# A change to a kernel

A Trainium2 kernel in Tile. Each change is traced through the code before it is run; then its result is given, and at the end why.

## The inputs

From the reference program:

~~~python
D_MODEL = 1024
BATCH = 1
SEQ = 512
DEPTH = 1
D_RNN = D_MODEL // 2
N_RNN_BLOCKS = 8
RNN_BLOCK = D_RNN // N_RNN_BLOCKS
CONV_WIDTH = 4
CONV_LEFT = 2
LRU_C = 8.0
N_ATTN_HEADS = 8
HEAD_DIM = 64
D_ATTN = N_ATTN_HEADS * HEAD_DIM
DILATED_PATTERNS = ((128, 1), (512, 4), (2048, 16))
Q_BLOCK = 128
N_BUCKETS = 32
MAX_DISTANCE = 1024
D_MIX = D_RNN + D_ATTN
D_IN = 2 * D_RNN + 3 * D_ATTN
D_FF = 4 * D_MODEL
EPS = 1e-6
NEG_INF = -1e30
kernel_name = "hybrid_rglru_dilated_attn_block"
_drawn_inputs = setup_inputs
def setup_inputs(seed: int = 0) -> dict:
    key = jax.random.key(seed)
    ks = jax.random.split(key, 24)
    f32 = jnp.float32
    def nrm(k, shape, s):
        return jax.random.normal(k, shape, f32) * s
    def gain(k, shape):
        return 1.0 + 0.02 * jax.random.normal(k, shape, f32)
    def lam(k):
        u = jax.random.uniform(k, (DEPTH, D_RNN), f32, minval=0.9, maxval=0.999)
        s = u ** (1.0 / LRU_C)
        return jnp.log(s) - jnp.log1p(-s)
    return {
        "x": jax.random.normal(ks[0], (BATCH, SEQ, D_MODEL), f32),
        "attn_norm_g": gain(ks[1], (DEPTH, D_MODEL)),
        "w_in": nrm(ks[2], (DEPTH, D_MODEL, D_IN), D_MODEL ** -0.5),
        "conv_w": nrm(ks[3], (DEPTH, CONV_WIDTH, D_RNN), CONV_WIDTH ** -0.5),
        "conv_b": nrm(ks[4], (DEPTH, D_RNN), 0.01),
        "lru_wa_fwd": nrm(ks[5], (DEPTH, N_RNN_BLOCKS, RNN_BLOCK, RNN_BLOCK), RNN_BLOCK ** -0.5),
        "lru_ba_fwd": nrm(ks[6], (DEPTH, D_RNN), 0.01),
        "lru_wx_fwd": nrm(ks[7], (DEPTH, N_RNN_BLOCKS, RNN_BLOCK, RNN_BLOCK), RNN_BLOCK ** -0.5),
        "lru_bx_fwd": nrm(ks[8], (DEPTH, D_RNN), 0.01),
        "lru_lam_fwd": lam(ks[9]),
        "lru_wa_bwd": nrm(ks[10], (DEPTH, N_RNN_BLOCKS, RNN_BLOCK, RNN_BLOCK), RNN_BLOCK ** -0.5),
        "lru_ba_bwd": nrm(ks[11], (DEPTH, D_RNN), 0.01),
        "lru_wx_bwd": nrm(ks[12], (DEPTH, N_RNN_BLOCKS, RNN_BLOCK, RNN_BLOCK), RNN_BLOCK ** -0.5),
        "lru_bx_bwd": nrm(ks[13], (DEPTH, D_RNN), 0.01),
        "lru_lam_bwd": lam(ks[14]),
        "rel_bias": nrm(ks[15], (N_BUCKETS, N_ATTN_HEADS), 0.5),
        "norm_rnn_g": gain(ks[16], (DEPTH, D_RNN)),
        "norm_attn_g": gain(ks[17], (DEPTH, D_ATTN)),
        "w_out": nrm(ks[18], (DEPTH, D_MIX, D_MODEL), D_MIX ** -0.5),
        "mlp_norm_g": gain(ks[19], (DEPTH, D_MODEL)),
        "w_up": nrm(ks[20], (DEPTH, D_MODEL, D_FF), D_MODEL ** -0.5),
        "w_down": nrm(ks[21], (DEPTH, D_FF, D_MODEL), D_FF ** -0.5),
        "final_norm_g": gain(ks[22], (D_MODEL,)),
    }
def setup_inputs(seed=0):
    import zlib
    import numpy as np
    out = dict(_drawn_inputs(seed))
    spreads = {}
    factors = {'lru_ba_fwd': 41.056,
     'lru_bx_fwd': 31.713,
     'lru_ba_bwd': 41.651,
     'lru_bx_bwd': 30.773,
     'norm_rnn_g': 74.933,
     'norm_attn_g': 79.315,
     'mlp_norm_g': 14.172,
     'final_norm_g': 22.615}
    for name, (base, spread) in spreads.items():
        noise = np.random.default_rng([zlib.crc32(name.encode()), seed]).standard_normal(out[name].shape)
        drawn = base * np.exp(spread * noise) if base else spread * noise
        out[name] = __import__('jax').numpy.asarray(drawn.astype(out[name].dtype))
    for name, factor in factors.items():
        out[name] = (out[name] * factor).astype(out[name].dtype)
    return out
~~~

## The kernel

This version passes the check below. Parts that the changes do not touch are left out, as marked.

~~~python
import math
from collections import deque
from contextlib import ExitStack
import numpy as np
import concourse.bass as bass
import concourse.tile as tile
from concourse import mybir
from concourse._compat import with_exitstack
from concourse.masks import make_identity
FT = mybir.dt.float32
FR = mybir.dt.float32r
AF = mybir.ActivationFunctionType
OP = mybir.AluOpType
P = 128
S = 512
D = 1024
KD = D // P
NH = 8
DH = 64
NBUCK = 32
# ... lines 21 to 29 left out
HF = NF // 2
NQ = HF // 4
# ... lines 32 to 48 left out
OSEQ = ("11", "21", "s2", "s3", "s4", "s1", "22")
RSEQ = ("11", "s2", "s3", "s4", "s1", "21", "22")
# ... lines 51 to 56 left out
NW = 3 * P
CW = 2 * P
def bias_onehot():
# ... lines 60 to 64 left out
        half = window // (2 * dil)
# ... lines 66 to 74 left out
    oh = np.zeros((NBUCK + 1, NW + CW), np.float32)
    oh[NBUCK, :] = NEG
    idx = np.arange(rel.size)
    keep = (m > 0) & ((np.abs(rel) <= NEAR) == (idx < NW))
    oh[bucket[keep], idx[keep]] = 1.0
    oh[NBUCK, idx[keep]] = np.log(m[keep].astype(np.float64)).astype(np.float32)
    return bias_rows(oh)
# ... lines 82 to 85 left out
def hybrid_kernel(ctx: ExitStack, tc, xw, xn, w_in, w_v, w_out, w_up, w_dn, gates, vecs, rel, onehot, fg, out):
    nc = tc.nc
    consts = ctx.enter_context(tc.tile_pool(name="consts", bufs=1))
    big = ctx.enter_context(tc.tile_pool(name="big", bufs=1))
    stream = ctx.enter_context(tc.tile_pool(name="stream", bufs=3))
    work = ctx.enter_context(tc.tile_pool(name="work", bufs=1))
    dram = ctx.enter_context(tc.tile_pool(name="dram", bufs=1, space=bass.MemoryType.DRAM))
    psum = ctx.enter_context(tc.tile_pool(name="psum", bufs=1, space=bass.MemoryType.PSUM))
# ... lines 94 to 97 left out
    def g_(name, dt=FT, shape=(P, S)):
        return work.tile(list(shape), dt, name=name, tag="g", bufs=NG)
    def small(name, w):
        return work.tile([P, w], FT, name=name, tag="sm%d" % w, bufs=8)
    def ps_(name, tag):
        return psum.tile([P, S], FT, name=name, tag=tag, bufs={"pj": 4, "gs": 2, "et": 2}[tag])
# ... lines 104 to 119 left out
    pwarm = ps_("pwarm", "et")
# ... lines 121 to 123 left out
        ts, tt = nc.gpsimd.tensor_scalar, nc.gpsimd.tensor_tensor
# ... lines 125 to 135 left out
        tt(z, z, e8, op=OP.mult)
        tt(z2, z, z, op=OP.mult)
# ... lines 138 to 143 left out
        tt(pl, pl, z, op=OP.mult)
        ts(pl, pl, 2.0, None, op0=OP.mult)
        tt(sp, pl, sp, op=OP.add)
# ... lines 147 to 163 left out
    cu, cq, cd_ = {}, {}, []
    for h in range(2):
# ... lines 166 to 172 left out
        cd_.append(len(chunks))
        for a, b in (("11", "s1"), ("s2", "22"), ("s3", "21")):
            for q in range(NQ):
                chunks.extend([(h, a, q), (h, b, q)])
        chunks.extend([(h, "s4", q) for q in range(NQ)])
    C_V, C_G, C_QK, C_WO, C_WA = 4, 8, 12, 20, 27
    raws, splits = {}, {}
# ... lines 180 to 182 left out
    def source(c):
# ... lines 184 to 187 left out
        return ublock(*c[:3]) if len(c) == 4 else wblock(*c)
    def oblock(b, half=1):
        return w_out[int(half), int(b[1]) - 1, int(b[0]) - 1]
    def wblock(h, b, q):
        return w_dn[h, int(b[1]) - 1, (int(b[0]) - 1) * NQ + q]
    plain = deque(i for i, c in enumerate(chunks) if c is not None and not (isinstance(c, tuple) and c[1][0] in "st"))
    def emit_dma():
        if plain:
            i = plain.popleft()
            r = stream.tile([P, 1024], FT, name="wraw", tag="wraw", bufs=3)
            nc.sync.dma_start(r, source(chunks[i]))
            raws[i] = r
    held, swap = {}, {}
    ON_DVE = (7, 8, 9)
    BY_DMA = [C_WA + OSEQ.index(w) for w in ("s2", "s3", "s4")]
    for (h, f0, kind), i in cq.items():
        if kind == "11" and (h, f0) != (0, 4):
            swap[i], swap[i + 1] = i + 1, i
    negs = {}
    def conv_neg(i, lo):
        act(lo, raws[i], AF.Copy, scale=-1.0)
        nc.gpsimd.dma_start(lo, raws[i], accum_op=OP.add)
# ... lines 210 to 221 stand in the diff
            if i in ON_DVE:
                nc.vector.tensor_copy(hi, raws[i])
            else:
                act(hi, raws[i], AF.Copy)
    def conv_lo(i):
        if i < len(chunks):
            i = swap.get(i, i)
            r = raws.pop(i)
            if i not in BY_DMA:
                lo = stream.tile([P, 1024], FR, name="wlo", tag="wlo", bufs=4)
                nc.vector.tensor_tensor(lo, r, f(splits[i][0]), op=OP.subtract)
                splits[i] += (lo,)
            c = chunks[i]
            if isinstance(c, tuple) and c[0] in ("o", "r"):
                if c[1][0] != "s":
                    emit_dma()
                elif c == ("r", "s2"):
                    nc.gpsimd.dma_start(r, oblock("21", 0), accum_op=OP.add)
                    raws[C_WO + RSEQ.index("s4")] = r
            elif isinstance(c, tuple) and len(c) == 4:
                h, kind, f0 = c[:3]
                if kind == "t1" and cq[h, f0, "t2"] not in raws:
                    nc.gpsimd.dma_start(r, ublock(h, "22", f0), accum_op=OP.add)
                    raws[cq[h, f0, "t2"]] = r
                elif kind == "22":
                    t = raws[cq[h, f0, "t3"]]
                    nc.vector.tensor_tensor(t, t, r, op=OP.add)
                elif kind in ("t2", "21"):
                    held[kind] = r
                    if len(held) == 2:
                        t = held.pop("t2")
                        nc.vector.tensor_tensor(t, t, held.pop("21"), op=OP.add)
                        raws[cq[h, f0, "t4"]] = t
                        emit_dma()
                if kind in ("11", "22"):
                    emit_dma()
# ... lines 258 to 265 stand in the diff
        if k == 2:
            conv_hi(c + 3)
        elif k == 4:
            conv_lo(c + 3)
    def feed_q(c, k):
        if k == 1:
            conv_hi(c + 3)
        elif k == 5:
            conv_lo(c + 3)
    def mm3(o, a, b, first, last, on=False):
        nc.tensor.matmul(o, lhsT=a[0], rhs=b[0], start=bool(first), stop=False, skip_group_check=on)
        nc.tensor.matmul(o, lhsT=a[0], rhs=b[1], start=False, stop=False, skip_group_check=on)
        nc.tensor.matmul(o, lhsT=a[1], rhs=b[0], start=False, stop=bool(last), skip_group_check=on)
    gwr = {}
    def gate_load(t):
        gwr[t] = g_("gwr", shape=(P, 4 * DH))
        nc.sync.dma_start(gwr[t], gates[t])
    h_hi = big.tile([P, KD, S], FR, name="h_hi", tag="bigA")
    h_lo = big.tile([P, KD, S], FR, name="h_lo", tag="bigB")
    XW = S + 3 * P
    xwt, w3 = [], []
    for k in range(KD):
        if 4 <= k < 7:
            xwt.append(stream.tile([P, 1024], FT, name="wraw", tag="wraw", bufs=3)[:, :XW])
        else:
            xwt.append(work.tile([P, 1024], FT, name="tw", tag="tw", bufs=4)[:, :XW])
        if k < 2:
            nc.sync.dma_start(xwt[k][:, :S], xw[k][:, :S])
            nc.sync.dma_start(xwt[k][:, S:], xw[k][:, S:])
        else:
            nc.sync.dma_start(xwt[k], xw[k])
    sqx = {}
    def cvx(k):
        x, w = xwt[k][:, :S], xwt[k][:, S:]
        act(h_hi[:, k, :], x, AF.Copy, scale=vec("ag", k))
        hi, lo = g_("w3h", FR), g_("w3l", FR)
        if k == 0:
            nc.vector.tensor_copy(hi[:, :3 * P], w)
        else:
            act(hi[:, :3 * P], w, AF.Copy)
        stt(h_lo[:, k, :], x, vec("ag", k), f(h_hi)[:, k, :], op0=OP.mult, op1=OP.subtract)
        nc.vector.tensor_tensor(lo[:, :3 * P], w, f(hi)[:, :3 * P], op=OP.subtract)
        w3.append((hi, lo))
    def sq(k):
# ... lines 310 to 316 stand in the diff
    next(spc)
    for k in range(1, KD):
        cvx(k)
        sq(k)
        if k >= 2:
            addsq(k - 1)
    emit_dma()
    for t in range(4):
        gate_load(t)
    emit_dma()
    addsq(7)
    emit_dma()
    def hk(k):
        return (h_hi[:, k, :], h_lo[:, k, :])
    def wk(c, k):
        if c < 3:
            return tuple(t[:, c * P:(c + 1) * P] for t in w3[k])
        hi, lo = splits[c]
        return (hi[:, k * P:(k + 1) * P], lo[:, k * P:(k + 1) * P])
    def fan(t, c, n, w):
        base = t[:, c:c + 1]
        return bass.AP(tensor=base.tensor, offset=base.offset, ap=[base.ap[0]] + ([[1, n]] if n > 1 else []) + [[0, w]])
    def rows_of(cols, tag):
        pr = ps_("prow", tag)
        for tt in range(4):
            nc.tensor.transpose(pr[:, tt * P:(tt + 1) * P], cols(tt), ident)
        return pr
# ... lines 344 to 350 left out
    def row_tile(cols, tag):
        pr = rows_of(lambda tt: fan(cols, tt, 1, P), tag)
        r = g_("rrow")
        act(r, pr, AF.Copy)
# ... lines 355 to 357 left out
        for tt in range(4):
            nc.tensor.matmul(pc[:, tt:tt + 1], lhsT=ss[:, tt * P:(tt + 1) * P], rhs=ones[:, 0:1], start=True, stop=True)
        return pc[:, 0:4]
    pxr = {t: ps_("pxr", "pj") for t in range(3)}
    for k in range(KD):
        if k == KD - 1:
            rcol = rstd_cols(col_sums(sqx[0], "et"), D)
# ... lines 365 to 369 left out
        for t in range(3):
            mm3(pxr[t], wk(t, k), hk(k), False, k == KD - 1)
    relt = consts.tile([NB3, P], FT, name="relt")
    BCOL = (slice(0, NW), slice(NW, NW + CW))
    oht = [work.tile([NB3, S], FT, name="oht", tag="g", bufs=NG)[:, :n] for n in (NW, CW)]
    nbd = dram.tile([NH, NW + CW], FT, name="nbd")
    ohr = []
    relr = consts.tile([NB3, P], FR, name="relr")
    def bias_round(i):
# ... lines 379 to 382 left out
        t = work.tile([NB3, S], FR, name="ohr", tag="g", bufs=NG)[:, :(NW, CW)[i]]
# ... lines 384 to 387 left out
    def bias_prep():
        for i in range(2):
            n = (NW, CW)[i]
            pbz = ps_("pbias", "pj")
# ... lines 392 to 412 left out
    def conv_b(t):
        xr, c = xrt.pop(t), xc[t]
# ... lines 415 to 424 left out
    def lru_gates(t):
        pg = [ps_("pg", "pj") for _ in range(4)]
# ... lines 427 to 434 left out
    def lru_x(t):
        for m, x in ((1, xc[t]), (3, xcs.pop(t))):
# ... lines 437 to 452 left out
    def scan_ops(t):
        hs = []
        def one(d):
            def pre():
                r, ix, a = gact[t, 2 * d], gact.pop((t, 2 * d + 1)), lru_a[t, d]
# ... lines 458 to 460 left out
            def run():
                r, ix, a = gact.pop((t, 2 * d)), hs.pop(), lru_a.pop((t, d))
# ... lines 463 to 470 left out
        def pre1():
            keep = hs.pop()
# ... lines 473 to 481 left out
    def scan_ops_end(t):
        def both():
            hs, g = scanned.pop(t), gt.pop(t)
# ... lines 485 to 496 left out
        if half in ssy:
# ... lines 498 to 503 left out
    def rnn_cols():
        rc[0] = rstd_cols(col_sums(ssy[0], "et"), S)
        rc[2] = consts.tile([P, 4], FT, name="nrc0")
        nc.vector.tensor_scalar(rc[2], rc[0], -1.0, None, op0=OP.mult)
    def proj_thunks(c, tag, done):
        o = {}
        def mk(k):
            def run():
                if k == 0:
                    o["p"] = ps_("pp", tag)
                mm3(o["p"], wk(c, k), hk(k), k == 0, k == KD - 1)
                feed(c, k)
                if k == KD - 1:
                    done(o["p"])
            return run
        return [mk(k) for k in range(KD)]
# ... lines 520 to 528 left out
    pxr[3] = ps_("pxr", "pj")
    def xmm(ks):
        for k in ks:
            mm3(pxr[3], wk(3, k), hk(k), k == 0, k == KD - 1)
    for i in (3, 4, 5):
        conv_hi(i)
    for i in (3, 4, 5):
        conv_lo(i)
    xmm((0,))
    rstd = row_tile(rcol, "et")
# ... lines 539 to 566 left out
    vtag = {0: "et", 2: "gs", 3: "gs", 1: "et"}
    steps = [(k, tt) for k in range(KD) for tt in (0, 2, 3, 1)]
    for n, (k, tt) in enumerate(steps):
# ... lines 570 to 572 left out
        hi, lo = splits[c]
        sl = slice((k % 2) * S, (k % 2 + 1) * S)
        tsl = slice(tt * P, (tt + 1) * P)
        mm3(pv[tt], (h_hi[:, k, tsl], h_lo[:, k, tsl]), (hi[:, sl], lo[:, sl]), k == 0, k == KD - 1)
# ... lines 577 to 582 left out
        if n == 6:
            conv_b(3)
            conv_lo(6)
        if n == 7:
            conv_hi(7)
            conv_lo(7)
        if n in (7, 9):
            bias_round((n - 7) // 2)
        if n == 12:
            conv_hi(8)
            conv_lo(8)
# ... lines 594 to 614 left out
    gsteps = [th for t in range(4) for th in proj_thunks(C_G + t, "pj", gate_done(t))]
# ... lines 616 to 635 left out
    et, en, zs = {}, {}, {}
# ... lines 637 to 639 left out
    def att_s(p, u0):
        if u0 == 0:
            pfar[p] = [ps_("pf", "pj") for _ in range(2)]
        pnear[p] = [ps_("pn", "gs") for _ in range(2)]
        for u in (u0, u0 + 1):
            k0, k1 = keys(u)
            o = (u - u0) * 2 * P + k0 - (320 - P * u)
            for c in range(4):
                r = slice(32 * c, 32 * c + 32)
                for e in range(2):
                    q = raw[p, 0][halves[e], u * P + 32 * c:u * P + 32 * c + 32]
                    nc.tensor.matmul(pnear[p][e][r, o:o + k1 - k0], lhsT=q, rhs=raw[p, 1][halves[e], k0:k1],
                                     start=u == u0, stop=True, skip_group_check=True)
        for u in range(4) if u0 == 0 else ():
            for c in range(4):
                r = slice(32 * c, 32 * c + 32)
                for e in range(2):
                    q = raw[p, 0][halves[e], u * P + 32 * c:u * P + 32 * c + 32]
                    nc.tensor.matmul(pfar[p][e][r, u * P:(u + 1) * P], lhsT=q, rhs=raw[p, 2][halves[e], (3 - c) * P:(4 - c) * P],
                                     start=u == 0, stop=True, skip_group_check=True)
# ... lines 660 to 676 left out
    def att_e(p, u):
# ... lines 678 to 681 left out
        for e in range(2):
# ... lines 683 to 686 left out
            nc.vector.tensor_tensor_reduce(t[:, o + a:o + a + n], pnear[p][e][:, b:b + n], tws[h][0][:, a:a + n],
                                           1.0, mf.pop((h, u)), OP.add, OP.min, mn)
            v = t[:, 64:3 * P] if u == 3 else t[:, :P + a + n]
            act(v, v, AF.Exp, scale=-1.0, bias=mn, accum_out=zs[p][:, 2 * u + e:2 * u + e + 1])
        if u == 3:
            for n in range(3):
                del raw[p, n]
            del tws[2 * p], tws[2 * p + 1]
    BLOCKS = {"a": ((0, 0), (1, 1), (1, 0), (2, 1)), "b": ((2, 0), (3, 1), (0, 1), (3, 0)), "c": ((0, 2), (1, 2), (2, 2), (3, 2))}
    def att_t(h, x):
        pt = ps_("pt", "et")
        for i, (u, b) in enumerate(BLOCKS[x]):
            c = (2 if u == 3 else 0) if b == 2 else b + (u != 3)
            nc.tensor.transpose(pt[:, i * P:(i + 1) * P], en[h][u][:, c * P:(c + 1) * P], ident)
        t = g_("ett")
        act(t, pt, AF.Copy)
        et[h, x] = t
        if x == "c":
            del en[h]
    zrow, rzbs = {}, {}
    def att_z(p):
        rz = small("rz", 8)
        nc.vector.reciprocal(rz, zs.pop(p))
        rzb = g_("rzb")
        nc.vector.tensor_copy(rzb, fan(rz, 0, 8, DH))
# ... lines 712 to 718 stand in the diff
        y_add(1)
    at, osum, osp = {}, {}, {}
    tl, tr = slice(0, TH), slice(TH, S)
    osb = {}
    def o_tiles(n):
        if n not in osp:
            osp[n] = (g_("oh", FR), g_("ol", FR))
        return osp[n]
    def o_src(n, k):
        return at[k][:, tl] if n == "11" else osum[n, k]
    def o_hi(n, k):
        act(o_tiles(n)[0][:, k * TH:(k + 1) * TH], o_src(n, k), AF.Copy)
    def o_lo(n, k):
        hi, lo = osp[n]
        c = slice(k * TH, (k + 1) * TH)
        nc.vector.tensor_tensor(lo[:, c], o_src(n, k), f(hi)[:, c], op=OP.subtract)
    def o_his(n):
        act(o_tiles(n)[0], osb[n], AF.Copy)
    def o_los(n):
        nc.vector.tensor_tensor(osp[n][1], osb[n], f(osp[n][0]), op=OP.subtract)
    def o_hi2(k):
        act(o_tiles(k)[0], at[2 + k], AF.Copy)
    def o_lo2(k):
        nc.vector.tensor_tensor(osp[k][1], at[2 + k], f(osp[k][0]), op=OP.subtract)
    def o_sum(n, k):
# ... lines 744 to 747 left out
        if n == "s1":
            nc.vector.tensor_tensor(o, at[k + 2][:, tr], a[:, tr], op=OP.subtract)
        elif n == "s2":
            stt(o, a[:, tl], -1.0, osum["s1", k], op0=OP.mult, op1=OP.subtract)
        elif n == "s3":
            nc.vector.tensor_tensor(o, a[:, tl], a[:, tr], op=OP.subtract)
        else:
            stt(o, osum["s2", k], -1.0, at[k + 2][:, tl], op0=OP.mult, op1=OP.subtract)
    def o_part(w, tt, k):
        if w in ("21", "s4"):
            c = slice((w == "s4") * TH + tt * P, (w == "s4") * TH + (tt + 1) * P)
            return [t[:, c] for t in osp[k]]
        return [t[:, k * TH + tt * P:k * TH + (tt + 1) * P] for t in osp[w]]
    def att_av(p):
        pav = ps_("pav", "et" if p < 2 else "gs")
        hs = [2 * p, 2 * p + 1]
        half = [pav[halves[e], :] for e in range(2)]
        def av(o, v, x, c, first, last):
            for e, h in enumerate(hs):
                nc.tensor.matmul(o(half[e]), lhsT=v[:, h * DH:(h + 1) * DH], rhs=c(et[h, x]),
                                 start=first, stop=last, skip_group_check=True)
# ... lines 769 to 775 left out
        for h in hs:
            for x in "abc":
                del et[h, x]
# ... lines 779 to 783 left out
    def av_y(p, pav):
        y = g_("yp")
        o = cols4(y, S - 1, (-P, 4), (-1, 4), (-4, 32))
        v = [x.rearrange("p (u c a) -> p u c a", u=4, c=4) for x in (pav, zrow.pop(p))]
# ... lines 788 to 793 left out
    def q_thunks(p, is_k, tag="pj"):
        c = C_QK + 2 * p + 1 - is_k
        o = {}
        def mk(k):
            def run():
                if k == 0:
                    o["p"] = ps_("pqk", tag)
                mm3(o["p"], wk(c, k), hk(k), k == 0, k == KD - 1)
                feed_q(c, k)
                if k == KD - 1:
                    (k_evac if is_k else q_evac)(p, o["p"])
            return run
        return [mk(k) for k in range(KD)]
    x1, x1n = {}, {}
    rsb, rsp = {}, {}
    def r_sum(n):
        o = rsb[n] = g_("rsum")
        for k in range(2):
            c = slice(k * TH, (k + 1) * TH)
            a, b = yrnn[k], yrnn[k + 2]
            if n == "s1":
                nc.vector.tensor_tensor(o[:, c], b[:, tr], a[:, tr], op=OP.subtract)
            elif n == "s2":
                stt(o[:, c], a[:, tl], -1.0, rsb["s1"][:, c], op0=OP.mult, op1=OP.subtract)
            elif n == "s3":
                nc.vector.tensor_tensor(o[:, c], a[:, tl], a[:, tr], op=OP.subtract)
            else:
                stt(o[:, c], rsb["s2"][:, c], -1.0, b[:, tl], op0=OP.mult, op1=OP.subtract)
# ... lines 822 to 825 left out
    def r_hi(n):
        rsp[n] = (g_("rh", FR), g_("rl", FR))
# ... lines 828 to 832 left out
    def r_part(w, tt, k):
        if w in ("21", "s4"):
            c = (w == "s4") * TH + tt * P
# ... lines 836 to 838 left out
    OEND = {"11": (0, 0), "21": (0, 0), "s1": (1, 1), "22": (0, 1), "s2": (0, 1), "s3": (1, 1), "s4": (1, 0)}
    def wo_thunks():
        pw = {}
        def mk(j, w, tt, k):
            b = {"21": "c", "s1": "b", "22": "b"}.get(w, "a")
            new = w in ("11", "21", "s1")
            def run():
                if new and k == 0:
                    pw[b, tt] = ps_("pwr", "pj")
                o = pw[b, tt]
                hi, lo = splits[C_WO + j]
                sl = slice(k * S, (k + 1) * S)
                mm3(o, r_part(w, tt, k), (hi[:, sl], lo[:, sl]), k == 0 and new, k == 1, True)
# ... lines 852 to 854 left out
                if m == 3:
                    conv_lo(C_WO + j + 3)
# ... lines 857 to 865 left out
    def load_r(w, bs):
        t = work.tile([P, 1024], FT, name="tw", tag="tw", bufs=4)
        nc.sync.dma_start(t, oblock(bs[0], 0))
        for b in bs[1:]:
            nc.gpsimd.dma_start(t, oblock(b, 0), accum_op=OP.add)
        raws[C_WO + RSEQ.index(w)] = t
# ... lines 872 to 888 left out
    for n in (5, 3, 1):
        fillers.insert(len(fillers) - n // 2, wt.pop(0))
    fillers.append(None)
    fillers.extend(wt)
    def load_x():
        xb = big.tile([P, KD, S], FT, name="x1", tag="bigA")
# ... lines 895 to 898 left out
        sums = (("s2", ("11", "12", "22")), ("s3", ("12", "22")), ("s1", ("11", "12")))
        for i, (n, bs) in enumerate(sums):
            raws[C_WA + OSEQ.index(n)] = ws[:, i, :]
            nc.sync.dma_start(ws[:, i, :], oblock(bs[0]))
        for i, (n, bs) in enumerate(sums):
            for b in bs[1:]:
                nc.gpsimd.dma_start(ws[:, i, :], oblock(b), accum_op=OP.add)
        raws[C_WA + OSEQ.index("s4")] = ws[:, 3, :]
    def sum_s4():
        s2, s4 = [raws[C_WA + OSEQ.index(n)] for n in ("s2", "s4")]
        nc.sync.dma_start(s4, s2)
        nc.gpsimd.dma_start(s4, oblock("21"), accum_op=OP.add)
    def rnn_end(t):
        last[t]()
    def rnn_sq(t):
        y_sq(yrnn[t], 0)
    def scaled(t):
        return lambda: act(yrnn[t], yrnn[t], AF.Copy, scale=vec("yg", t))
    def end(t):
        return lambda: rnn_end(t)
    def sq_(t):
        return lambda: rnn_sq(t)
    def add():
        y_add(0)
    def op(fn, *a):
        return lambda: fn(*a)
    plan = {(0, 0, 0): [end(0)], (0, 0, 2): [sq_(0), add], (0, 1, 0): [end(1)],
            (0, 1, 1): [sq_(1)],
            (0, 2, 3): [add], (0, 3, 1): [scaled(0)], (0, 3, 4): [op(load_r, "s2", ("11", "12", "22"))],
            (1, 0, 1): [scaled(1)], (1, 0, 2): [end(2)], (1, 1, 1): [op(load_r, "s3", ("12", "22"))],
# ... lines 929 to 935 stand in the diff
    for i in range(3):
        plan.setdefault((i, 1, 0), []).append(lambda p=i + 1: k_far(p))
    def beside(*key):
        for e in plan.pop(key, ()):
            e()
    for n in range(PRE):
        fill(1)
    assert not scans
    for key, fs in (((3, 3, 0), [(o_sum, "s3", 0), (o_sum, "s3", 1), (sum_s4,)]),
                    ((3, 3, 4), [(neg_first,)]),
                    ((4, 1, 4), [(o_sum, "s1", 0), (o_sum, "s2", 0), (o_sum, "22", 0)]),
                    ((4, 2, 0), [(o_hi, "11", 0), (o_hi, "11", 1)]),
                    ((4, 2, 1), [(o_lo, "11", 0), (o_lo, "11", 1), (o_hi2, 0)]),
                    ((4, 2, 4), [(o_his, "s3"), (o_lo2, 0)]),
                    ((4, 3, 0), [(o_los, "s3"), (act, warm, epsb, AF.Sqrt)])):
        plan[key] = [op(*a) for a in fs]
    FILL = {(3, u): (1, 1, 1, 0) for u in range(4)}
# ... lines 953 to 960 stand in the diff
                    load_tw(2 * i + 2)
                    load_tw(2 * i + 3)
# ... lines 963 to 968 stand in the diff
                    late_s.append(av_y(*late_y.pop()))
            if i < 4:
                if u == 0:
                    att_f(i, 0)
                    att_f(i, 1)
                att_e(i, u)
                if u == 1:
                    att_f(i, 2)
                    att_f(i, 3)
            if u == 0 and i >= 1:
                att_z(i - 1)
            beside(i, u, 0)
            fill(FILL.get((i, u), (1, 1, 1, 1))[0])
            beside(i, u, 1)
            fill(FILL.get((i, u), (1, 1, 1, 1))[1])
            if u == (2 if i == 4 else 0) and i >= 2:
                att_y(i - 2)
            beside(i, u, 2)
            fill(FILL.get((i, u), (1, 1, 1, 1))[2])
            beside(i, u, 3)
            fill(FILL.get((i, u), (1, 1, 1, 1))[3])
            beside(i, u, 4)
            if i == 0:
                v_far(u)
            if u == 3 and 1 <= i < 4:
                att_av(i - 1)
    assert not plan
    def load_t(half, n, f0):
        t = work.tile([P, 1024], FT, name="tw", tag="tw", bufs=4)
        nc.sync.dma_start(t, ublock(half, "12", f0))
        for b in {"t1": ("11",), "t2": ("11", "22"), "t3": ()}[n]:
# ... lines 1000 to 1013 stand in the diff
        g = 2 * i + tt
        if w in ("s4", "21", "s1", "22"):
            x1n[g, n] = g_("x1n")
        stt(x1n.get((g, n), x1[g, n]), po[b][tt], (nrc if n else rc[1])[:, g:g + 1], x1[g, n], op0=OP.mult, op1=OP.add)
    def h2_t(k, tag):
        if not hb:
            hb["h"] = big.tile([P, KD, S], FR, name="h2h", tag="bigB")
            hb["l"] = big.tile([P, KD, S], FR, name="h2l", tag="bigC")
        pt = ps_("pxt", tag)
        n, j = k // 4, k % 4
        for tt in range(4):
            nc.tensor.transpose(pt[:, tt * P:(tt + 1) * P], x1n[tt, n][:, j * P:(j + 1) * P], ident)
        act(hb["h"][:, k, :], pt, AF.Copy, scale=vec("mg", k))
        hm[k] = g_("hm")
        act(hm[k], pt, AF.Copy, scale=vec("mg", k))
    def h2_l(k):
        nc.vector.tensor_tensor(hb["l"][:, k, :], hm[k], f(hb["h"])[:, k, :], op=OP.subtract)
    att_av(3)
    att_y(3)
# ... lines 1033 to 1038 stand in the diff
    fill(5)
    cs = col_sums(ssy[1], "gs")
    rc[1] = consts.tile([P, 4], FT, name="rc1")
    act(rc[1], cs, AF.Sqrt, scale=1.0 / S, bias=epsb)
    nc.vector.reciprocal(rc[1], rc[1])
    nrc = consts.tile([P, 4], FT, name="nrc")
    nc.vector.tensor_scalar(nrc, rc[1], -1.0, None, op0=OP.mult)
    o_los("s2")
    o_his("s1")
    fill(len(fillers))
    o_his("22")
    def cv(j):
        return {0: lambda: conv_hi(C_WA + j), 3: lambda: conv_lo(C_WA + j)}
# ... lines 1052 to 1063 stand in the diff
                BES[w][i]()
        if w in ("s3", "s4", "s1"):
            load_t(0, {"s3": "t1", "s4": "t2", "s1": "t3"}[w], 4)
    h2h, h2l = hb["h"], hb["l"]
    ssn = {}
    r2 = {}
    def x1_sq(tt, n):
        s = small("ssn", 1)
        scr = g_("scr")
        act(scr, x1n[tt, n], AF.Square, accum_out=s)
        ssn[tt, n] = s
        if n == 1:
            r = consts.tile([P, 1], FT, name="r2_%d" % tt)
            nc.vector.tensor_tensor(r, ssn[tt, 0], s, op=OP.add)
            nc.vector.tensor_scalar(r, r, 1.0 / D, EPS, op0=OP.mult, op1=OP.add)
            nc.vector.reciprocal(r, r)
            r2[tt] = r
    rb, opa, opsplit, opdone = {}, {}, {}, set()
    def h2k(k):
        return (h2h[:, k, :], h2l[:, k, :])
    def up_pair(q):
        p = q % (HF // 4)
# ... lines 1086 to 1089 left out
        for n in ("s1", "s2", "s3", "22"):
            opa[n, p] = g_("as")
        a11, a21, a12, a22 = rb[p, 0], rb.pop((p, 1)), rb[q, 0], rb[q, 1]
        e, s2, s3, s4 = [opa[n, p] for n in ("s1", "s2", "s3", "22")]
        def end():
            stt(s4, s2, -1.0, a12, op0=OP.mult, op1=OP.subtract)
            opdone.add(p)
        opq.append(lambda: nc.vector.tensor_tensor(e, a22, a21, op=OP.subtract))
        opq.append(lambda: stt(s2, a11, -1.0, e, op0=OP.mult, op1=OP.subtract))
        opq.append(lambda: nc.vector.tensor_tensor(s3, a11, a21, op=OP.subtract))
# ... lines 1100 to 1116 left out
    SUMS = ("t1", "t2", "t3", "22")
# ... lines 1118 to 1120 left out
    def h_sums(k):
# ... lines 1122 to 1125 left out
        a, b = hm.pop(k), hm.pop(k + 4)
        e, s2, s3, s4 = [hsum[n, m][:, c] for n in SUMS]
        nc.vector.tensor_tensor(e, b[:, right], a[:, right], op=OP.subtract)
        stt(s2, a[:, left], -1.0, e, op0=OP.mult, op1=OP.subtract)
        nc.vector.tensor_tensor(s3, a[:, left], a[:, right], op=OP.subtract)
        stt(s4, b[:, left], -1.0, s2, op0=OP.mult, op1=OP.subtract)
# ... lines 1132 to 1142 left out
    def h_hi(n, m):
        hsp[n, m] = (g_("hh", FR), g_("hl", FR))
        act(hsp[n, m][0], hsum[n, m], AF.Copy)
    def h_lo(n, m):
        nc.vector.tensor_tensor(hsp[n, m][1], hsum.pop((n, m)), f(hsp[n, m][0]), op=OP.subtract)
# ... lines 1148 to 1187 left out
    def a_parts(w, q):
        return {"11": lambda: rb[q, 0], "21": lambda: rb[q + HF // 4, 0], "s4": lambda: rb[q + HF // 4, 1]}.get(w, lambda: opa[w, q])()
    def a_hi(w, q):
        if w == "s1":
            t = work.tile([P, 1024], FR, name="tw", tag="tw", bufs=4)
            hi, lo = t[:, :S], t[:, S:]
        else:
            hi, lo = g_("ah", FR), g_("al", FR)
        act(hi, a_parts(w, q), AF.Copy)
        opsplit[w, q] = (hi, lo)
    def a_lo(w, q):
        hi, lo = opsplit[w, q]
        nc.vector.tensor_tensor(lo, a_parts(w, q), f(hi), op=OP.subtract)
        if w in ("s1", "s2", "s3", "22"):
# ... lines 1202 to 1219 left out
    def fin(tt):
        r = rfs.pop(tt)
# ... lines 1222 to 1237 left out
    def fin_right(tt, p, b):
# ... lines 1239 to 1245 left out
        o = work.tile([P, 1024], FT, name="tw", tag="tw", bufs=4)
        act(o[:, AC:], xf[tt][:, AC:], AF.Copy, scale=r)
        nc.scalar.dma_start(rows[:, AC:], o[:, AC:])
        nc.vector.tensor_scalar(o[:, :AC], xf[tt][:, :AC], r, None, op0=OP.mult)
        nc.sync.dma_start(rows[:, :AC], o[:, :AC])
    def fin_other(tt):
        fin_half(tt, 1)
        if tt == 3:
            act(sso[3, 1], sso[3, 1], AF.Identity, scale=1.0 / D, bias=epsb)
        if tt == 3:
            xf[tt] = work.tile([P, 1024], FT, name="tw", tag="tw", bufs=4)
            x = xf[tt][:, S:]
        else:
            x = xf[tt] = g_("xf")
        nc.vector.tensor_tensor(x, x1n[tt, 1], fgt[1], op=OP.mult)
    def load_s1(half, ts, qs=range(NQ)):
        for q in qs:
            t = ts[:, q, :]
            nc.sync.dma_start(t, wblock(half, "11", q))
            nc.gpsimd.dma_start(t, wblock(half, "12", q), accum_op=OP.add)
            raws[cd_[half] + 2 * q + 1] = t
    def load_s3(half, q):
# ... lines 1268 to 1273 stand in the diff
    nr2 = {}
    for half in range(2):
        c0, cd = cu.get((half, 0)), cd_[half]
        rb_done.clear()
        opdone.clear()
        seq = chunks[cd:cd + 7 * NQ]
        todo = deque((w, q) for _, w, q in seq)
        start = 0
        if half == 0:
            start = 3
            pu = [ps_("pu", "pj") for _ in range(start)]
            for k in range(KD):
                if k == 1:
                    for j in range(4, 8):
                        h2_t(j, "et" if j < 6 else "gs")
                        h2_l(j)
                for i in range(start):
                    mm3(pu[i], wk(c0 + i, k), h2k(k), k == 0, k == KD - 1)
                    if i == 0:
                        feed(c0, k)
                if k in (2, 3, 4, 5):
                    h_sums(k - 2)
# ... lines 1296 to 1301 left out
            conv_lo(c0 + 4)
# ... lines 1303 to 1305 left out
            conv_lo(c0 + 5)
            up_evac(2, pu[2])
        def scale_neg():
            nonlocal ts
            ts = big.tile([P, NQ, 1024], FT, name="ts", tag="bigA")
# ... lines 1311 to 1317 left out
        def up_tile(ff, late=()):
            p = ps_("pu", "pj")
            c = cu[half, ff]
            for k in range(KD):
                mm3(p, wk(c, k), h2k(k), k == 0, k == KD - 1)
                feed(c, k)
                if (ff, k) in late:
                    late[ff, k]()
# ... lines 1326 to 1331 left out
        def up_step(kind, f0, late):
            bank, keep = banks.setdefault(f0, {}), keeps.setdefault(f0, {})
            x = {"t1": "c", "22": "c", "21": "b"}.get(kind, "a")
            if x not in bank:
                bank[x] = ps_("pu", {"a": "pj" if (half, f0) == (1, 0) else "gs", "b": "pj", "c": "et"}[x])
            c = cq[half, f0, kind]
            hi, lo = splits[c]
            for n in range(8):
                e, k = n // 4, n % 4
                sl = slice(n * P, (n + 1) * P)
                mm3(bank[x][:, e * TH:(e + 1) * TH], (hi[:, sl], lo[:, sl]), h_part(kind, k),
# ... lines 1343 to 1346 left out
                if (f0, kind, n) in late:
                    late[f0, kind, n]()
# ... lines 1349 to 1360 left out
        def load_1(q):
            def run():
                nonlocal ts
                if half == 1 and q == 0:
                    ts = big.tile([P, NQ, 1024], FT, name="ts", tag="bigA")
                load_s1(half, ts, (q,))
            return run
        late = {}
        qs = QUADS[half]
        for f0, f1 in zip(qs, qs[1:]):
            late[f0, "t2", 0] = lambda f1=f1: load_t(half, "t1", f1)
            late[f0, "22", 0] = lambda f1=f1: load_t(half, "t3", f1)
        if half == 0:
            late.update({(4, "11", 0): split_h("t2", 0), (4, "11", 5): split_h("t2", 1), (4, "t1", 1): split_h("22", 0), (4, "t1", 6): split_h("22", 1),
# ... lines 1375 to 1377 left out
        else:
            late.update({(0, "11", 1): split_h(*HSEQ[6]), (0, "t1", 1): split_h(*HSEQ[7])})
        if half == 0:
            late[8, "t3", 4], late[12, "11", 4], late[12, "t2", 1], late[12, "t2", 7] = [load_1(q) for q in range(4)]
        else:
            late[12, "t3", 4], late[4, "11", 4], late[4, "t2", 1], late[4, "t2", 7] = [load_1(q) for q in range(4)]
        for kind, f0 in up_steps(half)[start:]:
            ready = set(opdone)
            st["step"] = st.get("step", 0) + 1
            if kind == "n":
                up_tile(f0, late)
            else:
                up_step(kind, f0, late)
# ... lines 1391 to 1397 left out
        def evac(w, tt, p):
            if w == "11":
                add(p, 0, tt, 0)
            elif w == "s1":
                add(p, 1, tt, 1)
            elif w == "s2":
# ... lines 1404 to 1406 left out
            elif w == "s3":
# ... lines 1408 to 1412 left out
        def dmm(j, dst, tt, k2, c=slice(0, S), new=False):
            _, w, q = seq[j]
            hi, lo = splits[cd + j]
            sl = slice(k2 * S + c.start, k2 * S + c.stop)
            ah, al = opsplit[w, q]
            tsl = slice(k2 * TH + tt * P, k2 * TH + (tt + 1) * P)
            mm3(dst[tt][:, c], (ah[:, tsl], al[:, tsl]), (hi[:, sl], lo[:, sl]), new or q == 0 and k2 == 0 and w in ("11", "s1", "21"), q == NQ - 1 and k2 == 1, True)
        def dfeed(j, m):
            if m == 0:
                conv_hi(cd + j + 3)
            elif m == 1:
                conv_lo(cd + j + 3)
# ... lines 1425 to 1429 left out
        dtag = {"11": "gs", "s1": "et", "21": "pj"}
        dst = {}
        assert len(todo) <= 25
        for j in range(7 * NQ):
            _, w, q = seq[j]
            if q == 0:
                if w in dtag:
                    dst[w] = [ps_("pd", dtag[w]) for _ in range(2)]
                else:
                    dst[w] = dst["s1" if w == "22" else "11"]
            if w == "s4" and half == 1:
                break
            for tt in range(2):
                for k2 in range(2):
                    dmm(j, dst[w], tt, k2)
                    dfeed(j, 2 * tt + k2)
                if q == NQ - 1:
                    evac(w, tt, dst[w][tt])
            if w == "s1":
                del opsplit[w, q]
                load_s3(half, q)
            if j in S3_AT:
                for x in S3_AT[j]:
                    sum_s3(half, x)
            if half == 0 and j == 16:
                load_t(1, "t1", 0)
            if half == 0 and j == 22:
                load_t(1, "t3", 0)
            if half == 0 and j >= HJ:
                h_load(j - HJ)
            if half == 0 and j >= HJ + 2:
                h_hi(*HSEQ[j - HJ - 2])
# ... lines 1462 to 1468 stand in the diff
        if half == 1:
            b = 6 * NQ
            for j in range(b, b + NQ):
                for k2 in range(2):
                    dmm(j, dst["s4"], 0, k2)
                    dfeed(j, 2 + k2)
                if j == b:
                    conv_hi(cd + b + 3)
                    conv_lo(cd + b + 3)
                    fin_other(2)
                if j == b + 1:
                    fin_half(0, 0)
                    fin_r(0)
                if j == b + 2:
                    fin_half(1, 0)
                    fin(0)
                    fin_r(1)
                    fin_other(3)
            evac("s4", 0, dst["s4"][0])
            fin_half(2, 0)
            fin(1)
            fin_r(2)
            fin(2)
            ks = [(j, k2) for j in range(b, b + NQ) for k2 in range(2)]
            for j, k2 in ks[:-NL]:
                dmm(j, dst["s4"], 1, k2)
            for j, k2 in ks[-NL:]:
                dmm(j, dst["s4"], 1, k2, el)
            pr = ps_("pd", "pj")
            for j, k2 in ks[-NL:]:
                dmm(j, [None, pr], 1, k2, er, (j, k2) == ks[-NL])
            bl = fin_left(3, dst["s4"][1])
            fin_right(3, pr, bl)
def kernel(**inputs):
# ... lines 1503 to 1511 left out
    xT = a["x"][0].T.reshape(KD, P, S)
    arrs["xw"] = cont(np.concatenate([xT, wi[:, :3 * P].reshape(KD, P, 3 * P)], axis=2))
    arrs["xn"] = cont(a["x"][0].reshape(4, P, 2, S).transpose(0, 2, 1, 3).reshape(8, P, S))
    arrs["w_in"] = cont(wi[:, :2048].reshape(KD, P, 16, P).transpose(2, 1, 0, 3).reshape(16, P, 1024))
    arrs["w_v"] = cont(wi[:, 2048:].reshape(4, 2, P, S).transpose(0, 2, 1, 3).reshape(4, P, 1024))
    arrs["w_out"] = cont(a["w_out"][0].reshape(2, 2, 2, P, 2, S).transpose(0, 4, 1, 3, 2, 5).reshape(2, 2, 2, P, 1024))
    arrs["w_up"] = cont(a["w_up"][0].reshape(KD, P, NF, P).transpose(2, 1, 0, 3).reshape(NF, P, 1024))
# ... lines 1519 to 1549 left out
~~~

## The check

Each version is built for the chip and then run in the instruction-level simulator with its race detector on. The run must end, and the outputs must be finite and agree with the reference within bounds. A version can fail by a data race, a semaphore race, a deadlock, NaN or inf, wrong values, a read of memory that it has not written, or a refusal by the build. The simulator fills memory that was never written with NaN and refuses most reads of bytes that still belong to an earlier tile. Tile gives a tile its slot at its first write; tiles of one tag take their slots in the order in which the code first writes them, while other ready work may be reordered; a deadlock over slots is found when the kernel is built.

## Change 1, to the kernel above

~~~diff
--- before.py
+++ after.py
@@ -210,12 +210,14 @@
         negs[i] = lo
     def neg_first():
         conv_neg(BY_DMA[0], work.tile([P, 1024], FR, name="tw", tag="tw", bufs=4))
+    def neg_next(i):
+        conv_neg(i, stream.tile([P, 1024], FR, name="wlo", tag="wlo", bufs=4))
     def conv_hi(i):
         if i < len(chunks):
             i = swap.get(i, i)
             hi = stream.tile([P, 1024], FR, name="whi", tag="whi", bufs=4)
-            if i + 1 in BY_DMA[1:]:
-                conv_neg(i + 1, stream.tile([P, 1024], FR, name="wlo", tag="wlo", bufs=4))
+            if i + 1 == BY_DMA[2]:
+                neg_next(i + 1)
             splits[i] = (hi,)
             if i in BY_DMA:
                 splits[i] += (negs.pop(i),)
@@ -258,8 +260,9 @@
             elif isinstance(c, tuple) and c[1][0] == "s":
                 nxt = {"s1": ("s2", "22"), "s2": ("s4", "21")}.get(c[1])
                 if nxt:
-                    nc.gpsimd.dma_start(r, wblock(c[0], nxt[1], c[2]), accum_op=OP.add)
                     raws[cd_[c[0]] + {"s2": 2 * NQ + 2 * c[2], "s4": 6 * NQ + c[2]}[nxt[0]]] = r
+                    if (c[0], c[1]) != (1, "s2"):
+                        nc.gpsimd.dma_start(r, wblock(c[0], nxt[1], c[2]), accum_op=OP.add)
             else:
                 emit_dma()
     def feed(c, k):
@@ -310,7 +313,7 @@
         sqx[k] = g_("sqx")
         act(sqx[k], xwt[k][:, :S], AF.Square)
     def addsq(k):
-        nc.vector.tensor_tensor(sqx[0], sqx[0], sqx.pop(k), op=OP.add)
+        (nc.gpsimd if k == KD - 2 else nc.vector).tensor_tensor(sqx[0], sqx[0], sqx.pop(k), op=OP.add)
     cvx(0)
     next(spc)
     sq(0)
@@ -712,7 +715,7 @@
         rzbs[p] = rzb
     def att_r(p):
         rzb = rzbs.pop(p)
-        pr = rows_of(lambda tt: rzb[:, tt * P:(tt + 1) * P], "et" if p < 3 else "gs")
+        pr = rows_of(lambda tt: rzb[:, tt * P:(tt + 1) * P], "pj" if p < 3 else "gs")
         zrow[p] = g_("zrow")
         act(zrow[p], pr, AF.Copy)
     def att_y(p):
@@ -929,7 +932,7 @@
             (1, 1, 0): [sq_(2)], (1, 1, 2): [end(3)], (1, 1, 3): [scaled(2)], (1, 1, 4): [add],
             (1, 2, 0): [sq_(3)], (1, 2, 2): [scaled(3)], (1, 2, 4): [op(r_hi, "11")],
             (1, 3, 0): [op(r_sum, "s1")], (1, 3, 2): [op(r_lo, "11")], (1, 3, 3): [add], (1, 3, 4): [op(r_sum, "s2")] + [op(first_x, g, n) for n in range(2) for g in range(2)],
-            (2, 0, 0): [op(r_hi, "s2")], (2, 0, 1): [op(load_r, "s1", ("11", "12"))], (2, 0, 2): [rnn_cols], (2, 0, 4): [op(r_sum, "s3")],
+            (2, 0, 0): [op(r_hi, "s2")], (2, 0, 1): [op(load_r, "s1", ("11", "12"))], (2, 0, 4): [op(r_sum, "s3")],
             (2, 1, 2): [op(r_lo, "s2"), op(r_hi, "s3")], (2, 1, 4): [op(r_sum, "22")],
             (2, 2, 0): [op(r_lo, "s3"), op(r_hi, 2)], (2, 2, 3): [op(r_hi, 3)], (2, 2, 4): [op(r_lo, 2)],
             (2, 3, 2): [op(r_hi, "s1")], (3, 0, 2): [op(r_hi, "22")], (3, 1, 2): [op(r_lo, 3)], (3, 2, 2): [op(r_lo, "s1")], (3, 3, 2): [op(r_lo, "22")]}
@@ -953,8 +956,10 @@
     FILL.update({(4, 0): (0, 1, 0, 0), (4, 1): (0, 1, 0, 0), (4, 2): (0, 1, 0, 1), (4, 3): (0, 0, 0, 0)})
     for i in range(5):
         for u in range(4):
-            if u == 2 and i >= 1:
+            if (i, u) == (4, 2):
                 att_r(i - 1)
+            if (i, u) == (2, 1):
+                rnn_cols()
             if i < 4 and u in (0, 2):
                 att_s(i, u)
                 if i < 3 and u == 0:
@@ -963,6 +968,8 @@
             if i >= 1 and u < 3:
                 att_t(2 * i - 2, "abc"[u])
                 att_t(2 * i - 1, "abc"[u])
+                if u == 1 and i < 4:
+                    att_r(i - 1)
                 while late_s:
                     late_s.pop()()
                 if late_y:
@@ -1000,14 +1007,23 @@
             nc.gpsimd.dma_start(t, ublock(half, b, f0), accum_op=OP.add)
         raws[cq[half, f0, n]] = t
     hb, hm, po = {}, {}, {}
-    def wo_m(w, tt, k):
+    def wo_m(w, tt, k, late=False):
         b, tag = {"21": ("c", "pj"), "s1": ("b", "gs"), "22": ("b", "gs")}.get(w, ("a", "et"))
         new = w in ("11", "21", "s1")
         if new and tt == 0 and k == 0:
             po[b] = [ps_("pwo", tag) for _ in range(2)]
         hi, lo = splits[C_WA + OSEQ.index(w)]
         sl = slice(k * S, (k + 1) * S)
-        mm3(po[b][tt], o_part(w, tt, k), (hi[:, sl], lo[:, sl]), k == 0 and new, k == 1, True)
+        if not late:
+            mm3(po[b][tt], o_part(w, tt, k), (hi[:, sl], lo[:, sl]), k == 0 and new, k == 1, True)
+            return
+        oh, ol = o_part(w, tt, k)
+        for x in (oh, ol):
+            nc.tensor.matmul(po[b][tt], lhsT=x, rhs=hi[:, sl], start=False, stop=False, skip_group_check=True)
+        if k == 1:
+            for k2 in range(2):
+                nc.tensor.matmul(po[b][tt], lhsT=o_part(w, tt, k2)[0], rhs=lo[:, k2 * S:(k2 + 1) * S],
+                                 start=False, stop=k2 == 1, skip_group_check=True)
     def wo_x(w, tt):
         b = {"21": "c", "s1": "b", "22": "b"}.get(w, "a")
         i, n = OEND[w]
@@ -1033,6 +1049,7 @@
     o_hi2(1)
     o_sum("s1", 1)
     o_sum("s2", 1)
+    neg_next(BY_DMA[1])
     o_his("s2")
     o_sum("22", 1)
     o_lo2(1)
@@ -1052,12 +1069,12 @@
     BES = {w: cv(i + 3) for i, w in enumerate(OSEQ)}
     BES["21"].update({1: lambda: o_los("s1")})
     BES["s2"].update({1: lambda: o_los("22")})
-    BES["s1"].update({1: lambda: h2_t(0, "pj"), 2: lambda: h2_t(1, "pj"), 3: lambda: (conv_lo(C_WA + 8), h2_l(0))})
-    BES["22"].update({1: lambda: h2_t(2, "pj"), 2: lambda: (h2_t(3, "pj"), conv_lo(C_WA + 9)), 3: lambda: (h2_l(1), h2_l(2), h2_l(3))})
+    BES["s1"].update({2: lambda: (h2_t(0, "pj"), h2_t(1, "pj")), 3: lambda: (conv_lo(C_WA + 8), h2_l(0))})
+    BES["22"].update({2: lambda: (h2_t(2, "pj"), h2_t(3, "pj"), conv_lo(C_WA + 9)), 3: lambda: (h2_l(1), h2_l(2), h2_l(3))})
     for w in OSEQ:
         for i in range(4):
             tt, k = i // 2, i % 2
-            wo_m(w, tt, k)
+            wo_m(w, tt, k, w in ("s2", "s3", "s4"))
             if k == 1:
                 wo_x(w, tt)
             if i in BES[w]:
@@ -1268,6 +1285,8 @@
         t = work.tile([P, 1024], FT, name="tw", tag="tw", bufs=4)
         nc.sync.dma_start(t, wblock(half, "12", q))
         raws[cd_[half] + 4 * NQ + 2 * q] = t
+    def sum_s4d(q):
+        nc.gpsimd.dma_start(raws[cd_[1] + 6 * NQ + q], wblock(1, "21", q), accum_op=OP.add)
     def sum_s3(half, q):
         nc.gpsimd.dma_start(raws[cd_[half] + 4 * NQ + 2 * q], wblock(half, "22", q), accum_op=OP.add)
     ts = None
@@ -1462,7 +1481,9 @@
                 h_lo(*HSEQ[j - HJ - 2])
             if half == 1 and j in (4 * NQ, 4 * NQ + 1):
                 fin_other(j - 4 * NQ)
-            if half == 1 and j == 2 * NQ:
+            if half == 1 and 15 <= j < 15 + NQ:
+                sum_s4d(j - 15)
+            if half == 1 and j == 0:
                 fgt = [g_("fgt") for _ in range(2)]
                 for n in range(2):
                     nc.sync.dma_start(fgt[n], bass.AP(tensor=fg.tensor, offset=fg.offset + n * S, ap=[[0, P], [1, S]]))
~~~

### Trace

1. Hunks in order:
 - `neg_next` is added. Only chunk BY_DMA[2] still gets its negative inside `conv_hi`. Tag "wlo", 4 slots.
 - `conv_lo` skips the accumulate for (1,"s2").
 - `addsq(6)` goes to GpSimd, on `sqx[0]`.
 - `att_r` takes PSUM tag "pj" instead of "et" for p<3.
 - `rnn_cols` moves from (2,0,2) to (2,1).
 - `att_r(i-1)` moves from u==2 to u==1 for i<4, after `att_t`. (4,2) stays.
 - `wo_m` gets a `late` form for s2, s3, s4.
 - `neg_next(BY_DMA[1])` is called before `o_his("s2")`.
 - `h2_t` calls are regrouped in BES.
 - `sum_s4d` is added, at j = 15..18 of half 1.
 - The `fgt` load moves from j==8 to j==0 of half 1. It takes two "g" slots.

2. `neg_next`. C_WA=27 and OSEQ puts s2, s3, s4 at 2, 3, 4, so BY_DMA is 29, 30, 31. Before, `conv_hi(29)` made negative 30 and `conv_hi(30)` made 31. Now 30 comes from the explicit call, and `conv_hi(30)` still meets `i + 1 == BY_DMA[2]`. `negs.pop(30)` happens in `conv_hi(C_WA+3)`, in the main `wo_m` loop, later in the code. `raws[30]` is set by the same loop that sets `raws[29]`, which `sum_s4` reads at (3,3,0), so the key exists.

3. Does the early negative starve "wlo"? In the w_out thunks `conv_lo(C_WO + j + 3)` comes after the matmul of m==3. At step j the lows of j, j+1, j+2 are live: 3, and the negative makes 4. The next low waits on j's matmuls, already issued ahead of it. At chunk 27: lows 27, 28 and negative 30 are live, and 31 takes the fourth. Closed by the call order.

4. Deferred accumulate. NF=32 follows from `w_up` (D_FF/128), so HF=16, NQ=4. s2 chunks stand at 8, 10, 12, 14; `conv_lo` of them runs at j = 5, 7, 9, 11 and sets `raws[cd+24+q]`. `sum_s4d(q)` runs at j=15..18. First reader of `raws[cd+24]` is `conv_hi(cd+j+3)` at j=21. The break for s4 is at j=24. Each q is added once, after the subtract that read the old value, on a tracked tile. Right.

5. `addsq(6)`: fp32, SBUF operands on GpSimd, which the Trainium skill's GPSIMD page allows (only PSUM is closed to it). The next add of `sqx[0]` is k=7 on VectorE; Tile orders them.

6. `wo_m` late. For k=0: oh·hi, ol·hi with k=0 columns. For k=1: the same, then oh·lo for k2=0 and 1. That is all six products of two `mm3` calls. All use start=False onto bank "a", opened by "11" with start on its first matmul. The PSUM page says a matmul without `first_mm` adds where bits are set; they are. `wo_x` still follows k==1. Values hold.

7. BES: `h2_t(0..3)` need `x1n[*,0]`. "21" writes (0,0) and "s4" writes (1,0), both before "s1". `h2_l(0)` at s1 i=3 follows `h2_t(0)` at i=2; `h2_l(1..3)` follow at 22. `conv_lo(C_WA+8)` and `(C_WA+9)` are kept.

8. `rnn_cols` at (2,1): `y_add(0)` calls end at (1,3,3), so `ssy[0]` is complete. Its columns are wanted by the w_out thunks, which begin at the end of the filler queue.

9. `att_r` inputs. `att_z(i-1)` at u==0 sets `rzbs[i-1]`; `att_r(i-1)` pops it at u==1. `zrow` is ready before `av_y`, queued after `att_av` at u==3. Data order is sound.

10. Does "pj" have room? It holds 4 tiles. At i=1, 2: `pfar[p]` takes two in `att_s(i,0)`, the running q projection takes one, and one is left for `pr`. That fits.

11. At i=3: `pfar[3]` takes two at (3,0). The q projections of pair 3 must have ended, since `att_s(3,0)` reads `raw[3,0]`. Three w_out thunks are interleaved at the tail of that filler queue by `for n in (5, 3, 1)`, and (3,0) fills three more. A "new" w ("11") opens `pw["a", tt] = ps_("pwr", "pj")` for each tt with k==0; with two tt and two k, three thunks open both tt under either nesting. Bank "a" serves 11, s2, s3, s4, so these two tiles live far past (3,1). Two plus two is 4: "pj" is full.

12. Who frees a slot for `pr` in `att_r(2)` at (3,1)? Only `pfar[3]` can go, and its last readers are `att_f(3,2)` and `att_f(3,3)`. Those stand after `att_r` in the same pass: `att_t`, `att_r(i - 1)`, then `att_e(i, u)`, then `if u == 1: att_f(i, 2); att_f(i, 3)`. Formerly `att_r(2)` came at u==2 in "et".

13. Can `att_f` be reordered ahead? From TensorE it needs only finished far matmuls, so it may if it allocates nothing behind `pr`. `zrow[p] = g_("zrow")` is first written by the copy out of `pr`. `att_e` takes Exp over one range (for u < 3, `t[:, :P + a + n]`) holding far and near parts, so the far part is put in that tile by `att_f`, as an fp32 tile of the kind `g_` makes. If it is tag "g", its first write must follow `zrow`. Then: `pr` waits for `pfar`, `pfar` for `att_f`, `att_f`'s tile for `zrow`, `zrow` for `pr`. The tile's tag line and `att_f`'s body are left out, so this link is inferred rather than read.

14. `fgt` at j==0: two "g" slots held eight steps longer, before `fin_other` at j=16. NG is left out, so the total cannot be formed. It is a second, weaker slot risk.

15. Weighing. Arithmetic, keys and accumulation order hold. The most exposed place is `pr` as a fifth "pj" tile at (3,1), placed ahead of the readers that would free `pfar`, with `zrow` ahead of their output tile in "g". A slot cycle found by the build is the likeliest failure; a separate tag for the score tiles would let it through.

Verdict before the run: it deadlocks (chance of passing: 42 in 100).

### Result

The version deadlocked.

~~~text
DeadlockException: Deadlock detected!
Tile wraw_1982 (needed by I-1983, InstDMACopy from kernel.py::198) is waiting for a slot of tag 'wraw' (without tag= or offset=, a tile's tag is its name) of pool 'stream' (bufs=3); all of that tag's slots are held by wraw_1111, wraw_1178, wraw_1367.
Tile ts_3103 (needed by I-3175, InstDMACopy from kernel.py::1281) is waiting for a slot of tag 'bigA' of pool 'big' (bufs=1); all of that tag's slots are held by x1_1765.
Tile prow_1940 (needed by I-1941, InstMatmult from kernel.py::345) is waiting for a slot of tag 'pj' of pool 'psum' (bufs=4); all of that tag's slots are held by pf_1819, pf_1820, pwr_1733, pwr_1761.
If the tiles on a line above must be live at the same time, raise bufs= for their tag or give some of them another tag.
  line 1567, in kernel: with _tile.TileContext(nc) as tc:
~~~

## Trying a fix

Steps 11 and 12 found it: `prow_1940` is likely the `pr` of `att_r(2)`, the four "pj" holders being `pf_1819`, `pf_1820`, `pwr_1733` and `pwr_1761`. The repair gives that one call another tag; "gs" holds `pnear[3]` until `att_e(3, 1)`, so "et" serves.

~~~diff
--- before.py
+++ after.py
@@ -716,5 +716,5 @@
     def att_r(p):
         rzb = rzbs.pop(p)
-        pr = rows_of(lambda tt: rzb[:, tt * P:(tt + 1) * P], "pj" if p < 3 else "gs")
+        pr = rows_of(lambda tt: rzb[:, tt * P:(tt + 1) * P], {2: "et", 3: "gs"}.get(p, "pj"))
         zrow[p] = g_("zrow")
         act(zrow[p], pr, AF.Copy)
~~~

At (3,1) the two "et" slots hold only the `pt` tiles of `att_t(4, "b")` and `att_t(5, "b")`, whose copies stand before `att_r(2)`; `pav` of pair 1 was read at (2,3). So `pr` gets a slot without waiting on `att_f`. The `wraw` and `ts` lines likely follow from the same stall. The remaining risk is a later fault that this one hid, above all the two `fgt` tiles taken from "g" at j == 0. Chance of passing: 77 in 100.

The patched version passed the check.

The run confirms that giving `att_r(2)` an "et" slot cures the fault; the patched version was not run on a chip. It keeps the move to `u == 1` and gives up only "pj" for that call. Another place would be a call after `att_f(i, 3)`. The forecast's "was read at (2,3)" rests on left-out lines: `att_av(1)` calls `av_y` there at once, and `av_y` reads `pav`. The `fgt` risk did not show.

## Why change 1 failed

The deciding rule is the builder's, as the check states it: tiles of one tag are first written in code order, and a deadlock over slots is found when the kernel is built. Before the change `att_r(2)` stood at `u == 2`, after the `att_f` calls of pair 3, and took "et", so it did not compete for "pj" with the long-lived w_out accumulators. Why `att_f(3, 2)` and `att_f(3, 3)`, which step 12 takes for the last readers of `pfar[3]`, could not run first is not printed.

On a chip. The build stops while the instructions are being ordered, so no program exists and nothing reaches a chip.

The trace in hindsight. The verdict was right, and by the real cause. Steps 11 and 12 decided it, and the message settles step 11's count. The patched version keeps `att_r(2)` at `u == 1` and passes, so the tag was enough to cure it and the earlier place alone was no fault.

Step 13's link through tag "g" was openly inferred from left-out lines; the message names no "g" tile, so it stays inferred. Step 15's remedy, a separate tag for the score tiles, rests on that link and was not tried.

Step 14 raised a slot risk in "g", and step 3 asked the same of "wlo" and closed it. The patched version keeps both edits, so neither was a fault.

To carry over. When a tile is moved to another tag or earlier in the code, count that tag's live tiles at every trip, including long-lived accumulators opened by interleaved work, and check that the reads which free a slot stand before the new first write or can run without waiting on it.
